# A change to a kernel

A Trainium2 kernel in raw Bass. Each change is traced through the code before it is run; then its result is given, and at the end why.

## The inputs

From the reference program:

~~~python
D_MODEL = 1024
BATCH = 1
SEQ = 256
DEPTH = 2
GRID_W = 64
CTX_LEN = 256
HEAD_DIM = 64
MIX_WIDTH = D_MODEL
N_MIX_HEADS = MIX_WIDTH // HEAD_DIM
N_DIR = 2
RET_HEADS = N_MIX_HEADS // 4
RET_WIDTH = RET_HEADS * HEAD_DIM
RET_CHUNK = 128
GDN_HEADS = N_MIX_HEADS // 4
GDN_WIDTH = GDN_HEADS * HEAD_DIM
GDN_CHUNK = 64
GDN_CONV = 5
SWA_HEADS = N_MIX_HEADS - RET_HEADS - GDN_HEADS
SWA_KV_HEADS = SWA_HEADS // 4
SWA_GROUP = SWA_HEADS // SWA_KV_HEADS
SWA_WIDTH = SWA_HEADS * HEAD_DIM
SWA_KV_WIDTH = SWA_KV_HEADS * HEAD_DIM
WINDOW = 128
ATTN_BLOCK = 128
ROPE_BASE = 10000.0
RET_COLS = 4 * RET_WIDTH
GDN_COLS = 4 * GDN_WIDTH + 2 * N_DIR * GDN_HEADS
SWA_COLS = SWA_WIDTH + 2 * SWA_KV_WIDTH
IN_COLS = RET_COLS + GDN_COLS + SWA_COLS
DENSE_FF = 2816
N_EXPERTS = 8
TOP_K = 2
EXPERT_FF = 3584
MOE_BLOCK = 128
N_DENSE_LAYERS = (DEPTH + 1) // 2
N_MOE_LAYERS = DEPTH // 2
EPS = 1e-6
kernel_name = 'hybrid_retention_deltanet_swa_moe_dit'
~~~

The reference program's inputs, by name, type and shape:

~~~text
x: float32 [1, 256, 1024]
c: float32 [1, 1024]
ctx: float32 [1, 256, 1024]
c_ctx: float32 [1024]
ada_w: float32 [2, 1024, 6144]
ada_b: float32 [2, 6144]
norm1_g: float32 [2, 1024]
w_in: float32 [2, 1024, 2832]
ret_decay: float32 [2, 2, 4]
ret_gn_g: float32 [2, 256]
gdn_conv_w: float32 [2, 5, 768]
gdn_a_log: float32 [2, 2, 4]
gdn_dt_bias: float32 [2, 2, 4]
gdn_norm_g: float32 [2, 64]
swa_sink: float32 [2, 8]
w_out: float32 [2, 1024, 1024]
norm2_g: float32 [2, 1024]
ffn_w1: float32 [1, 1024, 2816]
ffn_w3: float32 [1, 1024, 2816]
ffn_w2: float32 [1, 2816, 1024]
router_w: float32 [1, 1024, 8]
moe_w1: float32 [1, 8, 1024, 3584]
moe_w3: float32 [1, 8, 1024, 3584]
moe_w2: float32 [1, 8, 3584, 1024]
final_g: float32 [1024]
~~~

## The kernel

This version passes the check below. Parts that the changes do not touch are left out, as marked.

~~~python
from contextlib import ExitStack
import numpy as np
import concourse.bass as bass
from concourse import mybir
F32 = mybir.dt.float32
I32 = mybir.dt.int32
ALU = mybir.AluOpType
ACT = mybir.ActivationFunctionType
AX_X = mybir.AxisListType.X
P = 128
D = 1024
DT = D // P
# ... lines 13 to 19 left out
CHUNK = 64
# ... lines 21 to 23 left out
EFF = 3584
EC = EFF // 512
# ... lines 26 to 37 stand in the diff
    _at += _n
NCONST = _at
NEARLY = CONST["head_mean"][0]
# ... lines 41 to 45 left out
def const_table():
    t = np.zeros((P, NCONST), np.float32)
    def put(name, a):
        o, n = CONST[name]
        t[:, o:o + n] = np.asarray(a, np.float32).reshape(P, n)
    r = np.arange(P)
    row, col = r[:, None], r[None, :]
    same = row // CHUNK == col // CHUNK
    put("ident", np.eye(P))
    put("ones", np.ones((P, P)))
# ... lines 56 to 63 stand in the diff
    put("before", row < col)
    put("iota", np.broadcast_to(col, (P, P)))
    lv = [(col // b == row // b + 1) & ((col // b) % 2 == 1) for b in LEVELS]
    put("level0", np.stack(lv, 1))
    put("level1", np.stack([m.T for m in lv], 1))
    j = np.arange(256).reshape(2, P).T[:, :, None]
    i = np.arange(256)[None, None, :]
    put("diff", i - j)
    put("diag2", 1.0 + (i == j))
    put("band", np.where(np.abs(i - j) <= 128, 0.0, NEG))
    n = np.arange(LAT, dtype=np.float32)
    inv = np.float32(10000.0) ** (-np.arange(16, dtype=np.float32) / np.float32(16))
    f = r % 32
    ang = np.where(f[:, None] < 16, (n // 64)[None, :], (n % 64)[None, :]).astype(np.float32) * inv[f % 16][:, None]
    put("cos", np.cos(ang))
# ... lines 79 to 84 stand in the diff
class Ledger:
    def __init__(self, nc, ctx, known):
# ... lines 87 to 92 left out
    def mark(self, name, key, n=1):
        self.count[name] = self.count.get(name, 0) + n
        assert (name, key) not in self.at, (name, key)
# ... lines 96 to 101 left out
    def note(self, name, key, value):
        assert (name, key) not in self.at, (name, key)
# ... lines 104 to 106 left out
def build(nc, A, out, ctab, known):
    ctx = ExitStack()
    with ctx:
        L = Ledger(nc, ctx, known)
        mark, when = L.mark, L.when
        def sb(name, n, dt=F32):
            return ctx.enter_context(nc.sbuf_tensor(name, [P, n], dt))
        ring = sb("ring", NSLOT * SLOT)
        xT = sb("xT", DT * TOK)[:, :].rearrange("p (k n) -> p k n", k=DT)
        hbuf = sb("hT", DT * TOK)
        hT = hbuf[:, :].rearrange("p (k n) -> p k n", k=DT)
        oT = hT
        table = sb("table", NCONST)
        work = sb("work", 6192)
        gates = sb("gates", 2048)
# ... lines 122 to 132 stand in the diff
            o, n = CONST[name]
            return table[:, o:o + n] if i is None else table[:, o + i * P:o + (i + 1) * P]
        ident = const("ident")
        eps = const("eps")
# ... lines 137 to 155 left out
        assert carve.at <= 5 * SLOT
# ... lines 157 to 159 left out
        assert carve.at == 5 * SLOT
# ... lines 161 to 167 left out
        def smk(h, part):
            return grp(smask, 3 * (h % 2) + part)
# ... lines 170 to 191 left out
        sm_at = [0]
        def sml(n):
            sm_at[0] += n
            return small[:, sm_at[0] - n:sm_at[0]]
        ab = sml(64)
        spz, spe, spl = sml(32), sml(32), sml(32)
        gl = sml(32)
# ... lines 199 to 204 left out
        ssq = sml(32)
        mx, nmx, rsm, es, den = (sml(4) for _ in range(5))
# ... lines 207 to 213 stand in the diff
        def rts(n):
            rt_at[0] += n
# ... lines 216 to 221 left out
        itemf = small[:, 352:424]
        items = itemf[:, :].rearrange("p (i u t) -> p i u t", i=3, u=12)
        poolone = sb("poolone", 1)
# ... lines 225 to 228 left out
        condv = cond[:, :].rearrange("p (k n) -> p k n", k=DT)
        loads = []
        where = {}
        def load(key, s, pieces):
            loads.append((key, s, pieces))
            where[key] = s
        def wtile(ap, c0, n):
            return ap[:, c0:c0 + n].rearrange("(k p) n -> p k n", p=P)
        def kslot(s, n=512):
            return slot(s)[:, 0:DT * n].rearrange("p (k n) -> p k n", k=DT)
        def load_ada(l, n, s):
            load(("ada", l, n), s, [(kslot(s), wtile(A["ada_w"][l], n * 512, 512))])
        for l in range(2):
# ... lines 242 to 245 left out
            for n, (name, c0) in enumerate((("gqk", 1024), ("gvz", 1536), ("kvab", None), ("sq", 2064),
                                            ("rqk", 0), ("rvg", 512))):
                v = kslot(n % 3)
# ... lines 249 to 253 left out
            if l == 0:
                for i, (la, n) in enumerate([(0, n) for n in range(4, 12)] + [(1, n) for n in range(12)]):
                    load_ada(la, n, i % 2)
            for n in range(2):
                load(("wo", l, n), n, [(kslot(n), wtile(A["w_out"][l], n * 512, 512))])
# ... lines 259 to 305 left out
        def bank(key):
            return psum[L.noted("bank", key, 0)]
        def full(key):
            return when(f"bank_full{L.noted('bank', key, 0)}", key)
        def read(key):
            assert key not in was_read, key
            was_read.add(key)
            return L.sem(f"bank_read{L.noted('bank', key, 0)}"), 1
        def drained(key):
            return L.sem(f"bank_read{L.noted('bank', key, 0)}"), L.noted("turn", key, 1)
# ... lines 316 to 329 left out
        def _(sp):
# ... lines 331 to 353 left out
            def expert(item, e):
# ... lines 355 to 357 left out
                for n, (kind, c) in enumerate(STREAM):
# ... lines 359 to 368 left out
                    else:
                        dst = kslot(s)
                        src = (w1e if kind == "w1" else w3e)[:, :, c * 512:(c + 1) * 512]
                    sp.dma_start(dst, src).then_inc(moe_slot_full[s], 16)
            with sp.Fori(0, EXPERTS) as e:
                expert(e, e)
            sp.wait_ge(ints_ready, 1)
            n_over = sp.value_load(ints[0:1, 0:1], min_val=0, max_val=3)
            with sp.Fori(0, ITEMS - EXPERTS) as o:
                with sp.If(o < n_over):
                    e = sp.value_load(ints[0:1, bass.ds(o + 1, 1)], min_val=0, max_val=EXPERTS - 1)
                    expert(o + EXPERTS, e)
# ... lines 381 to 385 left out
        def _(pe):
# ... lines 387 to 392 left out
            def mm(o, w, x, start=True, stop=True):
                return nc.tensor.matmul(o, w, x, start=start, stop=stop)
            def turn(o, x, n=P):
                return nc.tensor.transpose(o, x, ident[0:n, 0:n])
            def turn_vectors(l):
                pe.wait_ge(*when(f"vec_in{l}", l))
                o = product(("vec", l))
                turn(o[:, 0:NVEC], vrows[0:NVEC, l * P:(l + 1) * P], NVEC).then_inc(*filled(("vec", l)))
            pe.wait_ge(*when("early_in", 0))
            turn_vectors(0)
# ... lines 403 to 419 stand in the diff
                        else:
                            ins.then_inc(*filled(key))
                            fill_frees(("ada", l, n), key)
            def ada_turn(l, g):
# ... lines 424 to 430 stand in the diff
                o = product(("ss", n))
                for t in range(lo // P, TT):
# ... lines 433 to 439 stand in the diff
                    ins = mm(o[:, t * P:(t + 1) * P], rstd[:, t:t + 1].to_broadcast([P, P]), ident)
                ins.then_inc(*filled(("rstd", n)))
            def by_channel(key, w, c, x, lo=0, n=None, ks=range(DT), banks=range(8)):
                o = product(key, banks)
                for k in ks:
                    if n is not None:
                        pe.wait_ge(*when("mod", (n, k)))
                    ins = mm(o[:, lo:TOK], w[:, k, c * P:(c + 1) * P], x[:, k, lo:TOK], k == ks[0], k == ks[-1])
                ins.then_inc(*filled(key))
            def by_token(key, w, c0, n, t):
                o = product(key)
                for k in range(DT):
                    ins = mm(o[:, 0:n], hT[:, k, t * P:(t + 1) * P], w[:, k, c0:c0 + n], k == 0, k == DT - 1)
                ins.then_inc(*filled(key))
            def project(l):
                for name in ("gqk", "gvz", "kvab", "sq", "rqk", "rvg"):
# ... lines 456 to 458 left out
                    w = kslot(where[name, l])
# ... lines 460 to 483 left out
            def window(l):
                q0 = 0 if l == 0 else 2
                units = [(h, t) for h in range(8) for t in range(q0, TT)]
                def score(h, t):
# ... lines 488 to 495 left out
                    mm(o[:, 0:nk], sq[p * HD:p * HD + HD, m, t * P:(t + 1) * P], skd[p * HD:p * HD + HD, m // 2, 0:nk]
                       ).then_inc(*filled(("sc", l, h, t)))
                def turn_probs(h, t):
# ... lines 499 to 501 left out
                    for k in range(2 if t < 2 else 4):
                        ins = turn(o[:, k * P:(k + 1) * P], prob(i, 512)[:, k * P:(k + 1) * P])
                    ins.then_inc(*filled(("pt", l, h, t)))
                def values(h, t):
# ... lines 506 to 510 left out
                    o = psum[6 + m % 2]
                    pe.wait_ge(*drained(("pt", l, h, t)))
                    nk = 2 if t < 2 else 4
                    for k in range(nk):
                        ins = mm(o[p * HD:p * HD + HD, t * P:(t + 1) * P], sv[:, k, (h // 4) * HD:(h // 4) * HD + HD],
                                 pT[:, (i % 2) * 512 + k * P:(i % 2) * 512 + (k + 1) * P], k == 0, k == nk - 1)
                    if (p, t) == (1, TT - 1):
                        ins.then_inc(*filled(key))
# ... lines 519 to 526 stand in the diff
                        values(*units[i - 4])
            def retention(l):
# ... lines 529 to 533 left out
                def scores(h):
                    i, p = divmod(h, 2)
                    hp = slice(p * HD, p * HD + HD)
                    for part in range(parts):
                        key = ("rs", l, h, part)
                        o = product(key, range(6))
                        qs = slice(0, CTX) if part == 2 else slice(CTX, TOK)
                        for j in range(2):
                            kt = j if part != 1 else 2 + j
                            ins = mm(o[:, j * 256:(j + 1) * 256], rqk[hp, 2 + i, kt * P:(kt + 1) * P], rqk[hp, i, qs])
                        ins.then_inc(*filled(key))
                def values(h):
# ... lines 546 to 549 left out
                    o = psum[6 + i]
                    for part in range(parts):
                        pe.wait_ge(*drained(("rs", l, h, part)))
                    hp = slice(p * HD, p * HD + HD)
                    hv = slice(h * HD, h * HD + HD)
                    for j in range(2 if l == 0 else 0):
                        mm(o[hp, 0:CTX], rv[:, j, hv], smk(h, 2)[:, j * 256:(j + 1) * 256], j == 0, j == 1)
                    for j in range(4):
                        ins = mm(o[hp, CTX:TOK], rv[:, j, hv], smk(h, j // 2)[:, (j % 2) * 256:(j % 2 + 1) * 256],
# ... lines 559 to 563 left out
                pe.wait_ge(*when("log_decay", l))
                key = ("gsum", l)
# ... lines 566 to 592 stand in the diff
            def delta_prepare(l):
                for c in range(6):
                    pe.wait_ge(*when("conv_silu", (l, c)))
                for t in range(TT):
                    for part, cs in enumerate((range(4), range(4, 6))):
                        key = ("ct", l, t, part)
                        o = product(key)
                        for j, c in enumerate(cs):
# ... lines 601 to 607 stand in the diff
                    o = product(key)
                    for j in range(4):
# ... lines 610 to 619 stand in the diff
                at = 3 * (n % 2) + part
                if at == 0:
# ... lines 622 to 629 left out
                w = kslot(where["wo", l, m // 4])
                for k in ks[at:at + 1 + part]:
                    ins = mm(psum[L.at["bank", ("woe", l, m)]][:, CTX:TOK], w[:, k, (m % 4) * P:(m % 4 + 1) * P],
# ... lines 633 to 635 left out
            def delta(l, d):
                R6 = range(6)
                for t in range(TT):
# ... lines 639 to 641 left out
                    for j in range(4):
                        ins = turn(o[:, j * P:(j + 1) * P], kbuf(t)[:, j * P:(j + 1) * P])
# ... lines 644 to 646 left out
                    for h in range(4):
                        at = 16 * d + 4 * t + h
                        ins = mm(o[:, h * P:(h + 1) * P], gl[:, at:at + 1].to_broadcast([P, P]), const(f"incl{d}"))
# ... lines 650 to 656 stand in the diff
                        o = product(key, R6)
                        hp = slice(p * HD, p * HD + HD)
                        ts = slice(t * P, (t + 1) * P)
                        for i in range(2):
                            ins = mm(o[:, i * P:(i + 1) * P], qkT[hp, 2 + i, ts], grp(gKQ, t)[hp, i * P:(i + 1) * P])
                            if l and t < 2:
                                continue
# ... lines 664 to 670 stand in the diff
                    o = product(key, R6)
                    for h in range(4):
                        ins = turn(o[:, h * P:(h + 1) * P], grp(gTT, t)[:, h * P:(h + 1) * P])
                    ins.then_inc(*filled(key))
                def by_head(key, a, b, t):
                    o = product(key, R6)
                    for h in range(4):
                        hs = slice(h * P, (h + 1) * P)
                        ins = mm(o[:, hs], grp(a, t)[:, hs], grp(b, t)[:, hs])
# ... lines 680 to 695 left out
                for t in range(TT):
# ... lines 697 to 700 left out
                    for h in range(4):
                        i, p = divmod(h, 2)
                        th = grp(gTT, t)[:, h * P:(h + 1) * P]
                        hs = slice(h * HD, h * HD + HD)
# ... lines 705 to 710 stand in the diff
                    key = ("vn", l, d, n)
                    if (l, d, n) == (0, 1, 4):
                        ada_turn(1, 1)
# ... lines 714 to 717 left out
                    for i in range(2):
                        ins = mm(o[cs, i * P:(i + 1) * P], grp(gWU, t)[:, i * P + c * CHUNK:i * P + (c + 1) * CHUNK],
# ... lines 720 to 727 left out
                    for i in range(2 if shown else 0):
                        mm(psum[6 + i][:, cs], state[:, i, :],
                           grp(gKQ, t)[:, (2 + i) * P + c * CHUNK:(2 + i) * P + (c + 1) * CHUNK], True, False)
# ... lines 731 to 734 left out
                    for h in range(4):
                        i, p = divmod(h, 2)
                        hs = slice(h * HD, h * HD + HD)
                        ins = mm(o[p * HD:p * HD + HD, i * HD:(i + 1) * HD], grp(gKD, t, 256)[cs, hs], vnew[cs, hs])
                    ins.then_inc(*filled(key))
                    for h in range(4 if shown else 0):
                        i, p = divmod(h, 2)
                        ins = mm(psum[6 + i][p * HD:p * HD + HD, cs], vnew[:, h * HD:h * HD + HD],
                                 grp(gAtt, t)[:, h * P + c * CHUNK:h * P + (c + 1) * CHUNK], False, True)
# ... lines 744 to 746 left out
            def delta_finish(l):
                for i in range(2):
                    pe.wait_ge(*when("head_square", ("g", l, i)))
                    mm(product(("gvar", l, i), range(6))[:, needed(l):TOK], const("head_mean"), tmpB[:, needed(l):TOK])\
# ... lines 751 to 764 left out
            def out_project(l, lo):
                pe.wait_ge(*when("mixed", l))
                for n in range(2):
                    pe.wait_ge(*weights(("wo", l, n)))
                    for c in range(4):
                        m = 4 * n + c
                        if l == 0 and m < EARLY:
                            for k in (2, 3):
                                ins = mm(psum[L.at["bank", ("wo", 0, m)]][:, :], kslot(where["wo", 0, 0])[:, k, m * P:(m + 1) * P], oT[:, k, :], False, k == 3)
                            ins.then_inc(*filled(("wo", 0, m)))
                            continue
                        by_channel(("wo", l, 4 * n + c), kslot(where["wo", l, n]), c, oT, lo,
# ... lines 777 to 779 left out
            def ffn():
                for half, (f0, f1) in enumerate(FF_PARTS):
                    for f in range(f0, f1):
                        w = kslot(where["up", f - f % 2])
# ... lines 784 to 788 left out
                    for d in range(DT):
                        open_bank(pe, ("fy", half, d), d)
                    for f in range(f0, f1, 4):
# ... lines 792 to 796 left out
                        w = slot(where["down", f])[:, 0:m * D].rearrange("p (q n) -> p q n", q=m)
                        for d in range(DT):
                            for q in range(m):
                                ins = mm(psum[d][:, :], w[:, q, d * P:(d + 1) * P], hidT(f + q - f0),
                                         f == f0 and q == 0, last and q == m - 1)
                            if last:
                                ins.then_inc(*filled(("fy", half, d)))
                        if last:
                            fill_frees(("down", f), ("fy", half, DT - 1))
# ... lines 806 to 812 left out
                pe.wait_ge(phase_done, 4 * k)
            def full_here(key):
# ... lines 815 to 830 stand in the diff
                ada_bank[0] = None
                project(l)
                if l == 0:
                    ada_bank[0] = 5
                window(l)
                retention(l)
# ... lines 837 to 846 stand in the diff
                delta(l, 1)
# ... lines 848 to 854 stand in the diff
                if l == 1:
                    pe.sem_inc(moe_gate_done, EC)
# ... lines 857 to 868 left out
            for t in range(2):
                for k in range(DT):
                    ins = mm(o[:, t * 8:t * 8 + 8], hT[:, k, CTX + t * P:CTX + (t + 1) * P], router[:, k, :],
                             k == 0, k == DT - 1)
            ins.then_inc(*filled(key))
            for t in range(2):
                for q in range(2):
                    key = ("row", t, q)
                    o = product(key)
                    for j in range(4):
                        ins = turn(o[:, j * P:(j + 1) * P], hT[:, 4 * q + j, CTX + t * P:CTX + (t + 1) * P])
# ... lines 880 to 883 left out
            mm(o[:, 0:8], const("before"), sel[:, 0, :])
            mm(o[:, 8:16], const("ones"), sel[:, 0, :], True, False)
            mm(o[:, 8:16], const("before"), sel[:, 1, :], False, True)
            mm(o[:, 16:24], const("ones"), sel[:, 0, :], True, False)
            mm(o[:, 16:24], const("ones"), sel[:, 1, :], False, True).then_inc(*filled(key))
            for b in range(8):
                pe.wait_ge(L.sem(f"bank_read{b}"), uses[b])
            for t in range(2):
                for q in range(2):
                    pe.wait_ge(*drained(("row", t, q)))
            def gather():
                for q in range(2):
                    for j in range(4):
                        for t in range(2):
                            ins = mm(psum[GATHER_BANK[q]][:, j * P:(j + 1) * P],
# ... lines 899 to 979 left out
            for t in range(2):
                for q in range(2):
                    key = ("out", t, q)
                    o = product(key)
                    for j in range(4):
                        ins = turn(o[:, j * P:(j + 1) * P], hT[:, 4 * q + j, CTX + t * P:CTX + (t + 1) * P])
                    ins.then_inc(*filled(key))
        @block.scalar
        def _(act):
            step, settle = stepper(act, "act_step")
            def fn(o, i, f, **kw):
                return nc.scalar.activation(o, i, f, **kw)
            act.dma_start(table[:, 0:NEARLY], ctab[:, 0:NEARLY]).then_inc(*mark("early_in", 0, 16))
            for l in range(2):
# ... lines 994 to 1009 left out
                if l == 0:
                    act.wait_ge(*drained(("vec", 0)))
                    act.wait_ge(*when("cond_zero", 0))
                    fn(condv[:, :, 6:8], VEC[0][:, V_C:V_C + 16].rearrange("p (v k) -> p k v", v=2), ACT.Silu)\
                        .then_inc(*mark("cond", 0))
                for i, src in enumerate((A["ret_decay"][l].rearrange("d h -> (d h)"),
# ... lines 1016 to 1021 left out
            for k in range(1, DT, 2):
                act.wait_ge(*full(("x", k)))
                fn(xT[:, k, :], bank(("x", k))[:, :], ACT.Copy).then_inc(*read(("x", k)))
            def ada_rows(l, g):
# ... lines 1026 to 1032 stand in the diff
                    if n == 4:
                        act.wait_ge(*when("final_residual", k))
# ... lines 1035 to 1038 left out
                fn(root[:, lo // P:TT], bank(("ss", n))[:, lo // P:TT], ACT.Sqrt, bias=eps, scale=1.0 / D)\
# ... lines 1040 to 1042 left out
                if n == 0:
                    ada_rows(0, 0)
# ... lines 1045 to 1053 left out
            def project(l):
                lo = needed(l)
                act.wait_ge(*when("pads", l))
                for c in range(6):
# ... lines 1058 to 1060 left out
                    fn(cin[:, c, s0:2, 2:258], bank(key)[:, s0 * CTX:TOK].rearrange("p (s n) -> p s n", n=CTX),
                       ACT.Copy).then_inc(*read(key))
# ... lines 1063 to 1085 left out
                fn(spl, spe, ACT.Ln, bias=table[:, CONST["ones"][0]:CONST["ones"][0] + 1])\
                    .then_inc(*mark("gate_exps", l))
            def window(l):
                units = [(h, t) for h in range(8) for t in range(0 if l == 0 else 2, TT)]
                def turned(i):
# ... lines 1091 to 1094 left out
                    fn(pT[:, (i % 2) * 512:(i % 2) * 512 + nk], bank(key)[:, 0:nk], ACT.Copy).then_inc(*read(key))
                def out_tile(m):
# ... lines 1097 to 1099 left out
                    fn(oT[:, 4 + m, lo:TOK], bank(key)[:, lo:TOK], ACT.Copy).then_inc(*read(key))
# ... lines 1101 to 1118 left out
            def retention(l):
# ... lines 1120 to 1126 stand in the diff
                    step(fn(m[:, 512:1024], m[:, 512:1024], ACT.Exp))
                    step(fn(m[:, 0:512], const("diff"), ACT.Exp, scale=lgt[:, h:h + 1], bias=l256[:, h:h + 1]))
                    fn(tmpB[:, :], const("diff"), ACT.Exp, scale=ln1[:, h:h + 1], bias=l256[:, 4 + h:5 + h])\
# ... lines 1130 to 1134 left out
                for i in range(2):
                    key = ("ro", l, i)
                    act.wait_ge(*full(key))
                    fn(oraw2[i][:, lo:TOK], bank(key)[:, lo:TOK], ACT.Copy).then_inc(*read(key))
                for i in range(2):
                    act.wait_ge(*drained(("rmean", l, i)))
                    fn(osq2[i][:, lo:TOK], oraw2[i][:, lo:TOK], ACT.Square).then_inc(*mark("head_square", ("r", l, i)))
                for i in range(2):
# ... lines 1143 to 1148 stand in the diff
                    act.wait_ge(*full(key))
                    if t >= 2:
                        act.wait_ge(*when("squares_summed", (l, t - 2)))
                    fn((tmpA, tmpB)[t % 2][:, :], bank(key)[:, :], ACT.Square).then_inc(*mark("qk_square", (l, t)))
                    fn(tok[:, t, 0:512], bank(key)[:, :], ACT.Copy).then_inc(*read(key))
                act.wait_ge(*when("squares_summed", (l, 3)))
                fn(ssq, ssq, ACT.Sqrt, bias=eps).then_inc(*mark("qk_root", l))
                for t in range(TT):
                    key = ("qkt", l, t)
                    act.wait_ge(*full(key))
                    fn(qkT[:, :, t * P:(t + 1) * P], bank(key)[:, :].rearrange("p (c n) -> p c n", c=4), ACT.Copy)\
                        .then_inc(*read(key))
            def delta(l, d):
                def copy_out(key, dst):
                    act.wait_ge(*full(key))
                    fn(dst, bank(key)[:, :], ACT.Copy).then_inc(*read(key))
                for t in range(TT):
                    copy_out(("kq", l, d, t), grp(gKQ, t))
                for t in range(TT):
                    act.wait_ge(*when("decay_masked", (l, d, t)))
# ... lines 1169 to 1174 stand in the diff
                for t in range(TT):
                    copy_out(("wu", l, d, t), grp(gWU, t))
            def delta_finish(l):
                lo = needed(l)
                for i in range(2):
# ... lines 1180 to 1186 left out
                    fn(tmpA[:, lo:TOK], bank(("gvar", l, i))[:, lo:TOK], ACT.Sqrt, bias=eps).then_inc(*read(("gvar", l, i)))
# ... lines 1188 to 1193 left out
            def phase_leave():
                step(fn(one[:, 0:1], eps, ACT.Copy))
# ... lines 1196 to 1199 left out
            for l in range(2):
                norm(2 * l)
                project(l)
                window(l)
                retention(l)
# ... lines 1205 to 1212 stand in the diff
                delta(l, 1)
                if l == 0:
                    ada_rows(1, 1)
                delta_finish(l)
                if l == 0:
                    ada_rows(1, 2)
# ... lines 1219 to 1227 left out
            fn(one[:, 0:1], eps, ACT.Copy).then_inc(*mark("route_exp", 0))
            for t in range(2):
                for q in range(2):
                    key = ("row", t, q)
                    act.wait_ge(*full(key))
                    fn(hrow[:, t, q * 512:(q + 1) * 512], bank(key)[:, :], ACT.Copy).then_inc(*read(key))
            def rows_out(q):
                fn(hg[:, 4 * q:4 * q + 4, :], psum[GATHER_BANK[q]][:, :].rearrange("p (k n) -> p k n", k=4),
                   ACT.Copy).then_inc(moe_rows_ready, 1)
            def item(u):
                def turned(c):
                    act.wait_ge(moe_turned, u * EC + (c + 2))
                    act.wait_ge(moe_down_done, u * EC + (EC if c < 2 else EC + c - 1))
                    fn(mhT[:, (c % 2) * 512:(c % 2) * 512 + 512], psum[4][:, :], ACT.Copy).then_inc(moe_hidT_ready, 1)
                for c in range(EC):
                    act.wait_ge(moe_gate_done, u * EC + (EC + c + 1))
                    act.wait_ge(moe_hid_ready, u * EC + max(c, 1))
                    fn((tmpA, tmpB)[c % 2][:, :], psum[c % 2][:, :], ACT.Silu).then_inc(moe_silu_ready, 1)
                    if c == 0:
                        act.wait_ge(moe_spread, u + 1)
                        fn(spread, psum[3][:, 0:256], ACT.Copy).then_inc(moe_spread_ready, 1)
# ... lines 1249 to 1277 left out
        def _(dve):
# ... lines 1279 to 1282 left out
            v.memset(cond[:, :], 0.0).then_inc(*mark("cond_zero", 0))
# ... lines 1284 to 1290 left out
            def ada(l, g):
                key = ("adaT", l, g)
                dve.wait_ge(*full(key))
                dve.wait_ge(*drained(("vec", l)))
                ms = slice(16 * g, 16 * g + 16)
                v.tensor_tensor(modv[l][:, ms, :].rearrange("p (j c) v -> p j c v", j=4),
                                bank(key)[:, 0:32].rearrange("p (c j v) -> p j c v", c=4, j=4),
                                VEC[l][:, ms].rearrange("p (j c) -> p j c", j=4).unsqueeze(3)
                                .broadcast_to([P, 4, 4, 2]), ALU.add).then_inc(*read(key))
                dve.wait_ge(*drained(key))
                if g != 1:
                    w = g // 2
                    m = modv[l][:, 24 * w + 8:24 * w + 16, :]
                    gain = VEC[l][:, V_N2 if w else V_N1:][:, 0:8].unsqueeze(2).broadcast_to([P, 8, 2])
                    v.scalar_tensor_tensor(out=m, in0=m, scalar=1.0, in1=gain, op0=ALU.add, op1=ALU.mult)\
                        .then_inc(*mark("scales", (l, w)))
# ... lines 1307 to 1429 left out
            def retention(l):
                def args(h):
                    m = dec(h)
                    step(v.tensor_scalar(tmpA[:, :], const("diff"), lsum[:, h:h + 1], 0.0, ALU.mult, ALU.min))
                    settle()
                    v.scalar_tensor_tensor(out=m[:, 512:1024], in0=const("diff"), scalar=ln1[:, h:h + 1],
# ... lines 1436 to 1444 left out
                for h in range(4):
                    m = dec(h)
                    dve.wait_ge(*when("decays_exp", (l, h)))
                    step(v.tensor_tensor(m[:, 512:1024], m[:, 512:1024], const("diag2"), ALU.mult))
# ... lines 1449 to 1456 left out
                    for part in range(2 if l else 3):
                        key = ("rs", l, h, part)
                        dve.wait_ge(*full(key))
                        v.scalar_tensor_tensor(out=smk(h, part), in0=bank(key)[:, :], scalar=SCALE,
# ... lines 1461 to 1468 stand in the diff
                        for p in range(2):
# ... lines 1470 to 1493 left out
            def delta_prepare(l):
# ... lines 1495 to 1508 left out
                for t in range(TT):
                    dve.wait_ge(*drained(("ct", l, t, 0)))
                    x = tok[:, t, 0:512].rearrange("p (h n) -> p h n", n=HD)
                    v.tensor_tensor(x, x, ssq[:, 8 * t:8 * t + 8].unsqueeze(2).broadcast_to([P, 8, HD]), ALU.mult)\
                        .then_inc(*mark("qk_unit", (l, t)))
            def delta(l, d):
                for t in range(TT):
# ... lines 1516 to 1518 left out
                    v.tensor_tensor(grp(gP1, t).rearrange("p (h n) -> p h n", h=4),
                                    bank(key)[:, :].rearrange("p (h n) -> p h n", h=4),
                                    gcs[:, at:at + 4].unsqueeze(2).broadcast_to([P, 4, P]), ALU.subtract)\
                        .then_inc(*read(key))
                for t in range(TT):
                    dve.wait_ge(*when("decay_ready", (l, d, t)))
                    for p in range(2):
                        key = ("kkqk", l, d, t, p)
                        dve.wait_ge(*full(key))
                        for j, dst in enumerate((gAT,) if l and t < 2 else (gAT, gAtt)):
# ... lines 1529 to 1535 left out
                for t in range(TT):
                    dve.wait_ge(*when("NT", (l, d, 0, t)))
                    v.tensor_tensor(grp(gTT, t).rearrange("p (h n) -> p h n", h=4),
                                    ident.unsqueeze(1).broadcast_to([P, 4, P]),
                                    grp(gNT, t).rearrange("p (h n) -> p h n", h=4), ALU.subtract)\
                        .then_inc(*mark("TT_first", (l, d, t)))
                for lv in range(1, 6):
                    for t in range(TT):
                        for name, dst in (("TP", gT), ("TTP", gTT)):
# ... lines 1545 to 1549 left out
                                dve.wait_ge(*(drained(("T0", l, d, t)) if name == "TP" else when("TT_first", (l, d, t))))
                            else:
# ... lines 1552 to 1557 stand in the diff
                v.memset(state[:, :, :], 0.0).then_inc(*mark("state_zero", (l, d)))
                for n, (t, c) in enumerate(steps(d)):
                    cs = slice(c * CHUNK, (c + 1) * CHUNK)
# ... lines 1561 to 1577 left out
                    if (l, d, n) == (0, 1, 4):
                        ada(1, 1)
# ... lines 1580 to 1618 left out
            def ffn():
                for half, (f0, f1) in enumerate(FF_PARTS):
# ... lines 1621 to 1625 left out
                    for k in range(DT):
                        if half:
                            dve.wait_ge(*drained(("fy", 0, k)))
                        residual(0, ("fy", half, k), k, 40, 0)
                        if half and k >= 2:
# ... lines 1631 to 1637 left out
            for l in range(2):
# ... lines 1639 to 1644 left out
                retention(l)
                phase_leave()
# ... lines 1647 to 1653 stand in the diff
                delta(l, 1)
                delta_finish(l)
                if l == 0:
                    ada(1, 2)
# ... lines 1658 to 1672 left out
            ex = const("expert")
            step(v.tensor_tensor(less, ex.unsqueeze(1).broadcast_to([P, 8, 8]),
                                 ex.unsqueeze(2).broadcast_to([P, 8, 8]), ALU.is_lt))
# ... lines 1676 to 1678 left out
            for t in range(2):
                a = lgts[:, t, :].unsqueeze(1).broadcast_to([P, 8, 8])
                b = lgts[:, t, :].unsqueeze(2).broadcast_to([P, 8, 8])
# ... lines 1682 to 1700 left out
            step(v.tensor_tensor(wexp, wexp, wsum.unsqueeze(2).broadcast_to([P, 2, 8]), ALU.mult))
# ... lines 1702 to 1715 left out
                    v.tensor_scalar(dst[:, t * P:(t + 1) * P], const("iota"), itemf[:, t:t + 1],
                                    itemf[:, 24 * i + t:24 * i + t + 1], ALU.is_equal, ALU.mult)\
# ... lines 1718 to 1756 left out
            def item(u):
                for c in range(EC):
# ... lines 1759 to 1761 left out
                    v.tensor_tensor(hid[:, (c % 2) * 512:(c % 2) * 512 + 512], (tmpA, tmpB)[c % 2][:, :],
                                    psum[2 + c % 2][:, :], ALU.mult).then_inc(moe_hid_ready, 1)
# ... lines 1764 to 1769 left out
                                v.tensor_scalar(dst[:, t * P:(t + 1) * P], const("iota"),
                                                itemf[:, bass.ds(u * 2 + (t + 2), 1)],
                                                itemf[:, bass.ds(u * 2 + (t + 2 + 24 * i), 1)],
                                                ALU.is_equal, ALU.mult).then_inc(moe_picks, 1)
# ... lines 1774 to 1776 left out
                v.tensor_copy(yrow[:, 0:512], psum[6][:, :]).then_inc(moe_y_half, 1)
                dve.wait_ge(moe_y_half, u + 1)
                v.tensor_copy(yrow[:, 512:1024], psum[7][:, :]).then_inc(moe_y_ready, 1)
# ... lines 1780 to 1914 left out
~~~

## The check

Each version is built for the chip and then run in the instruction-level simulator with its race detector on. The run must end, and the outputs must be finite and agree with the reference within bounds. A version can fail by a data race, a semaphore race, a deadlock, NaN or inf, wrong values, a read of memory that it has not written, or a refusal by the build. The simulator fills memory that was never written with NaN and refuses most reads of bytes that still belong to an earlier tile.

## Change 1, to the kernel above

~~~diff
--- before.py
+++ after.py
@@ -26,12 +26,13 @@
 ITEMS = EXPERTS + 3
 NEG = -1e30
 SLOT = 4096
+COND = 38
 NSLOT = 7
 LEVELS = (1, 2, 4, 8, 16, 32)
 CONST = {}
 _at = 0
-for _name, _n in (("ident", P), ("ones", P), ("eps", 1), ("expert", 8), ("head_mean", P), ("incl0", P), ("incl1", P), ("half0", P),
-                  ("half1", P), ("neg0", P), ("neg1", P), ("before", P), ("iota", P), ("same", P),
+for _name, _n in (("ident", P), ("ones", P), ("eps", 1), ("expert", 8), ("fold", 8), ("head_mean", P), ("incl0", P), ("incl1", P), ("half0", 1),
+                  ("half1", 1), ("neg0", P), ("neg1", P), ("before", P), ("iota", P), ("same", P),
                   ("level0", 6 * P), ("level1", 6 * P), ("diff", 512), ("diag2", 512),
                   ("band", 512), ("cos", LAT), ("sin", LAT)):
     CONST[_name] = (_at, _n)
@@ -56,8 +57,8 @@
     put("head_mean", (row // HD == col // HD) / HD)
     put("incl0", same & (row <= col))
     put("incl1", same & (row >= col))
-    put("half0", np.broadcast_to(row < CHUNK, (P, P)))
-    put("half1", np.broadcast_to(row >= CHUNK, (P, P)))
+    put("half0", row < CHUNK)
+    put("half1", row >= CHUNK)
     put("same", same)
     put("neg0", np.where(same & (col >= row), 0.0, NEG))
     put("neg1", np.where(same & (col <= row), 0.0, NEG))
@@ -79,6 +80,7 @@
     put("sin", np.sin(ang) * np.where(r % 64 < 32, -1.0, 1.0)[:, None])
     put("eps", np.full((P, 1), EPS))
     put("expert", np.broadcast_to(np.arange(8), (P, 8)))
+    put("fold", row % 32 == np.arange(8)[None, :])
     return t
 def needed(l):
     return 0 if l == 0 else CTX
@@ -122,11 +124,11 @@
         tmpA, tmpB = sb("tmpA", 512), sb("tmpB", 512)
         vecT = sb("vecT", 2 * P)
         mods = [sb(f"mods{l}", 96) for l in range(2)]
-        cond = sb("cond", DT * 14)
+        cond = sb("cond", DT * COND)
         arow = sb("arow", 512)
         one = sb("one", 1)
         rows = sb("rows", 64)
-        small = sb("small", 720)
+        small = sb("small", 600)
         ints = sb("ints", 4, I32)
         psum = [ctx.enter_context(nc.psum_tensor(f"bank{i}", [P, 512], F32)) for i in range(8)]
         def const(name, i=None):
@@ -207,7 +209,7 @@
         lgt, lsum, l256, ln1, ealog = sml(8), sml(4), sml(8), sml(4), sml(8)
         sink8 = sml(8)
         root, rstd = sml(TT), sml(TT)
-        assert sm_at[0] <= 720, sm_at
+        assert sm_at[0] <= 600, sm_at
         router = sb("router", 64)[:, :].rearrange("p (k e) -> p k e", k=DT)
         rt = small[:, 0:352]
         rt_at = [0]
@@ -403,17 +405,19 @@
             ada_at = [0]
             def ada(count):
                 for _ in range(count):
-                    l, n, k = ada_at[0] // (12 * DT), ada_at[0] // DT % 12, ada_at[0] % DT
+                    l, n, half = ada_at[0] // 24, ada_at[0] // 2 % 12, ada_at[0] % 2
                     ada_at[0] += 1
                     g, j = divmod(n, 4)
                     key = ("ada", l, g)
-                    if (j, k) == (0, 0):
+                    if (j, half) == (0, 0):
                         open_bank(pe, key, 5)
-                    if k == 0:
+                    if half == 0:
                         pe.wait_ge(*weights(("ada", l, n)))
-                    ins = mm(psum[5][0:8, :], condv[:, k, 6 - 2 * j:14 - 2 * j], kslot(where["ada", l, n])[:, k, :],
-                             (j, k) == (0, 0), (j, k) == (3, DT - 1))
-                    if k == DT - 1:
+                    for c in range(4):
+                        k = 4 * half + c
+                        ins = mm(psum[5][32 * c:32 * c + 32, :], condv[:, k, 6 - 2 * j:38 - 2 * j],
+                                 kslot(where["ada", l, n])[:, k, :], (j, half) == (0, 0), (j, half) == (3, 1))
+                    if half:
                         if j < 3:
                             ins.then_inc(*mark("ada_slot_used", (l, n)))
                             L.note("released", ("ada", l, n), ("ada_slot_used", (l, n)))
@@ -424,7 +428,7 @@
                 pe.wait_ge(*drained(("ada", l, g)))
                 o = product(("adaT", l, g), range(6))
                 for c in range(4):
-                    ins = turn(o[:, 8 * c:8 * c + 8], arow[0:8, c * P:(c + 1) * P], 8)
+                    ins = mm(o[:, 8 * c:8 * c + 8], arow[:, c * P:(c + 1) * P], const("fold"))
                 ins.then_inc(*filled(("adaT", l, g)))
             def norm(n, lo=0):
                 pe.wait_ge(*when("squares_added", (n, DT - 1)))
@@ -433,7 +437,7 @@
                     ins = mm(o[:, t:t + 1], squares(n)[:, 0, t * P:(t + 1) * P], const("ones")[:, 0:1])
                 ins.then_inc(*filled(("ss", n)))
                 if n == 0:
-                    ada(2)
+                    ada(1)
                 pe.wait_ge(*when("inverse_root", n))
                 o = product(("rstd", n))
                 for t in range(lo // P, TT):
@@ -519,8 +523,6 @@
                 for i in range(len(units) + 4):
                     if i < len(units):
                         score(*units[i])
-                    if l == 0 and i < 4 * DT:
-                        ada(1)
                     if 0 <= i - 3 < len(units):
                         turn_probs(*units[i - 3])
                     if 0 <= i - 4 < len(units):
@@ -566,27 +568,26 @@
                 o = product(key, range(6))
                 for d in range(2):
                     mm(o[:, 16 * d:16 * d + 16], const(f"incl{d}"), gl[:, 16 * d:16 * d + 16])
-                for j, name in enumerate(("same", "half0", "half1")):
-                    ins = mm(o[:, 32 + 32 * j:64 + 32 * j], const(name), gl)
+                mm(o[:, 32:64], const("same"), gl)
+                for j, name in enumerate(("half0", "half1")):
+                    ins = mm(o[:, 64 + 32 * j:96 + 32 * j], const(name).to_broadcast([P, P]), gl)
                 ins.then_inc(*filled(key))
                 for h in range(4 + 1):
                     if h < 4:
                         scores(h)
-                    if l == 0:
-                        ada(2)
-                    if h == 1 and l == 0:
-                        ada_turn(0, 1)
+                    if l == 0 and h < 4:
+                        ada(1)
                     if h >= 1:
                         values(h - 1)
                 for i in range(2):
                     if l == 0:
-                        ada(2)
+                        ada(1)
                     pe.wait_ge(*drained(("ro", l, i)))
                     mm(product(("rmean", l, i), range(6))[:, lo:TOK], const("head_mean"), oraw2[i][:, lo:TOK])\
                         .then_inc(*filled(("rmean", l, i)))
                 for i in range(2):
                     if l == 0:
-                        ada(2)
+                        ada(1)
                     pe.wait_ge(*when("head_square", ("r", l, i)))
                     mm(product(("rvar", l, i), range(6))[:, lo:TOK], const("head_mean"), osq2[i][:, lo:TOK])\
                         .then_inc(*filled(("rvar", l, i)))
@@ -601,7 +602,7 @@
                             ins = turn(o[:, j * P:(j + 1) * P], acc2[:, c, t * P:(t + 1) * P])
                         ins.then_inc(*filled(key))
                 if l == 0:
-                    ada(7)
+                    ada(2)
                 for t in range(TT):
                     key = ("qkt", l, t)
                     pe.wait_ge(*when("qk_unit", (l, t)))
@@ -610,10 +611,10 @@
                         ins = turn(o[:, j * P:(j + 1) * P], tok[:, t, j * P:(j + 1) * P])
                     ins.then_inc(*filled(key))
                 if l == 0:
-                    ada(2)
+                    ada(1)
             def between(l, d, n, part):
                 if l == 0:
-                    ada((2 if d else 3, 2)[1 - part])
+                    ada(1 if part or (d and n >= 4) else 0)
                     return
                 ks = (0, 1, 4, 5, 6, 7)
                 m = 4 * d + n // 2
@@ -650,7 +651,7 @@
                     ins.then_inc(*filled(key))
                 for t in range(TT):
                     if l == 0 and t:
-                        ada(2 if d == 0 else 4)
+                        ada(1)
                     pe.wait_ge(*drained(("kq", l, d, t)))
                     for p in range(2):
                         key = ("kkqk", l, d, t, p)
@@ -664,7 +665,7 @@
                             ins = mm(o[:, (2 + i) * P:(3 + i) * P], qkT[hp, 2 + i, ts], qkT[hp, i, ts])
                         ins.then_inc(*filled(key))
                 if l == 0:
-                    ada(2 if d == 0 else 4)
+                    ada(1)
                 for t in range(TT):
                     key = ("T0", l, d, t)
                     pe.wait_ge(*when("TT_first", (l, d, t)))
@@ -705,6 +706,8 @@
                         mm(o[p * HD:p * HD + HD, i * P:(i + 1) * P], grp(gRW, t, 256)[:, hs], th)
                         ins = mm(o[:, 256 + h * HD:256 + h * HD + HD], th, grp(gRU, t, 256)[:, hs])
                     ins.then_inc(*filled(key))
+                if (l, d) == (0, 0):
+                    ada_turn(0, 2)
                 pe.wait_ge(*when("state_zero", (l, d)))
                 for n, (t, c) in enumerate(steps(d)):
                     cs = slice(c * CHUNK, c * CHUNK + CHUNK)
@@ -815,16 +818,16 @@
                 return L.sem(f"bank_full{L.at['bank', key]}"), L.at[f"bank_full{L.at['bank', key]}", key]
             pe.wait_ge(*when("cond", 0))
             ada_bank[0] = 5
-            ada(DT)
+            ada(2)
             pe.wait_ge(*when("x_in", 3))
             for k in range(DT):
                 o = product(("x", k))
                 for t in range(TT):
                     ins = turn(o[:, t * P:(t + 1) * P], xin[:, t * D + k * P:t * D + (k + 1) * P])
                 ins.then_inc(*filled(("x", k)))
-            ada(2 * DT)
+            ada(4)
             norm(0)
-            ada(DT - 2)
+            ada(1)
             ada_turn(0, 0)
             pe.wait_ge(*when("table_in", "all"))
             for l in range(2):
@@ -837,10 +840,10 @@
                 phase_leave(("rvar", l, 1))
                 delta_prepare(l)
                 if l == 0:
-                    ada(5)
+                    ada(1)
                 phase_enter(2 * l + 1)
                 if l == 0:
-                    ada_turn(0, 2)
+                    ada_turn(0, 1)
                 delta(l, 0)
                 if l == 0:
                     ada_turn(1, 0)
@@ -848,7 +851,7 @@
                 delta_finish(l)
                 if l == 0:
                     ada_turn(1, 2)
-                    assert ada_at[0] == 24 * DT
+                    assert ada_at[0] == 48
                 phase_leave(("gvar", l, 1))
                 phase_enter(2 * l + 2)
                 ada_bank[0] = None
@@ -1026,7 +1029,7 @@
                 act.wait_ge(*full(("ada", l, g)))
                 if (l, g) != (0, 0):
                     act.wait_ge(*full(("adaT", l if g else 0, (g - 1) % 3)))
-                fn(arow[0:8, :], bank(("ada", l, g))[0:8, :], ACT.Copy).then_inc(*read(("ada", l, g)))
+                fn(arow[:, :], bank(("ada", l, g))[:, :], ACT.Copy).then_inc(*read(("ada", l, g)))
             def norm(n, lo=0):
                 l, w = divmod(n, 2)
                 for k in range(DT):
@@ -1120,7 +1123,6 @@
                 lo = needed(l)
                 if l == 0:
                     act.wait_ge(*when("table_in", "all"))
-                    ada_rows(0, 1)
                 for h in range(4):
                     act.wait_ge(*when("decay_args", (l, h)))
                     m = dec(h)
@@ -1143,6 +1145,8 @@
                     act.wait_ge(*full(("rvar", l, i)))
                     fn(odev2[i][:, lo:TOK], bank(("rvar", l, i))[:, lo:TOK], ACT.Sqrt, bias=eps)\
                         .then_inc(*read(("rvar", l, i)))
+                if l == 0:
+                    ada_rows(0, 1)
             def delta_prepare(l):
                 for t in range(TT):
                     key = ("ct", l, t, 0)
@@ -1169,6 +1173,8 @@
                     fn(grp(gP1, t), grp(gP1, t), ACT.Exp).then_inc(*mark("decay_ready", (l, d, t)))
                 for t in range(TT):
                     copy_out(("T0", l, d, t), grp(gT, t))
+                if (l, d) == (0, 0):
+                    ada_rows(0, 2)
                 for v in range(1, 6):
                     for t in range(TT):
                         copy_out(("P1", l, d, v, t), grp(gP1, t))
@@ -1205,8 +1211,6 @@
                 phase_leave()
                 delta_prepare(l)
                 phase_enter(2 * l + 1)
-                if l == 0:
-                    ada_rows(0, 2)
                 delta(l, 0)
                 if l == 0:
                     ada_rows(1, 0)
@@ -1461,8 +1465,6 @@
                                                in1=m[:, 0:512] if part == 0 else m[:, 512:1024],
                                                op0=ALU.mult, op1=ALU.mult).then_inc(*read(key))
                     dve.wait_ge(*drained(("rs", l, h, 1 if l else 2)))
-                    if (l, h) == (0, 0):
-                        ada(0, 1)
                     if h == 0:
                         dve.wait_ge(*when("gate_sums_exp", l))
                         step(v.tensor_tensor(bgf, beta, gex[:, 0:32], ALU.mult))
@@ -1552,6 +1554,8 @@
                                 dve.wait_ge(*drained((name, l, d, lv - 1, t)))
                             v.tensor_tensor(grp(dst, t), grp(dst, t), bank(key)[:, :], ALU.subtract)\
                                 .then_inc(*read(key))
+                if (l, d) == (0, 0):
+                    ada(0, 2)
                 if d:
                     dve.wait_ge(*drained(("su", l, 0, 7)))
                 step(v.memset(vnew, 0.0))
@@ -1647,7 +1651,7 @@
                 delta_prepare(l)
                 phase_enter(2 * l + 1)
                 if l == 0:
-                    ada(0, 2)
+                    ada(0, 1)
                 delta(l, 0)
                 if l == 0:
                     ada(1, 0)
~~~

### Trace

1. The hunks in order.
- Constants: `COND = 38`; new eight-column `fold`; `half0`/`half1` shrink from 128 columns to 1, with matching `put` lines.
- Buffers: `cond` becomes `DT * COND`; `small` and its assertion go from 720 to 600.
- PE `ada`: one unit is now half a weight tile, four matmuls into partitions `32 * c` of bank 5.
- `ada_turn`: four transposes become matmuls of all 128 `arow` partitions with `fold`.
- `norm`, `window`, `retention`, `delta_prepare`, `between`, `delta` and the main sequence get new `ada` counts. `ada_turn(0, 1)` moves to the start of delta, and `ada_turn(0, 2)` into `delta(0, 0)` after `wu`.
- `gsum`: `half0`/`half1` are read through `to_broadcast`.
- ACT: `arow` is copied whole; `ada_rows(0, 1)` goes to the end of retention and `ada_rows(0, 2)` to after the `T0` copies.
- DVE: `ada(0, 1)` goes to before `delta(0, 0)`, and `ada(0, 2)` to after the level loop.

2. Constants. The order is ident 0, ones 128, eps 256, expert 257, fold 265, head_mean 273. `NEARLY = CONST["head_mean"][0]` is 273, so the early DMA `table[:, 0:NEARLY]` carries `fold`, and PE waits `when("early_in", 0)` before any product. `put("fold", row % 32 == np.arange(8)[None, :])` gives 128 by 8, and `row < CHUNK` gives 128 by 1; both fit the `reshape(P, n)`. The first `gsum` comes after `pe.wait_ge(*when("table_in", "all"))`. Another reader of `half0` in left-out lines cannot be seen.

3. Space. `cond` grows 304 - 112 = 192 floats. The table changes by 8 - 254 = -246, and `small` by -120. The net is 174 floats less per partition. Does the tighter `assert sm_at[0] <= 600` hold? Printed allocations are 64 + 96 + 32 + 32 + 20 + 32 + 8 + 8 = 292, and lines 199 to 204 are left out, so the total cannot be formed. The fixed views `small[:, 0:352]` and `small[:, 352:424]` fit in 600.

4. Stationary operand of `ada`. `condv[:, k, 6 - 2 * j:38 - 2 * j]` has 32 columns. For j=0 it is 6:38, with the condition in local columns 0 and 1; for j=1 it is 4:36, local 2 and 3; for j=3 it is 0:32, local 6 and 7. The last index, 37, is inside the row of 38. The other columns come from `v.memset(cond[:, :], 0.0)`, which ACT waits on through `cond_zero` before writing 6:8; PE waits on `cond`. Nothing unwritten is read.

5. The products. At half 0, c=0..3 takes k=0..3; at half 1, k=4..7. Quadrant c therefore holds k=c plus k=4+c in row 2j+v, and each k occurs once. M=32 at output partitions 0, 32, 64 and 96 is a column tile of the array, which the Trainium skill (TensorE, packing small matmuls) allows at exactly those starts, with K=128. N=512 fp32 is one bank.

6. Does the start flag of c=1 wipe the sum of c=0? At (j, half) = (0, 0) all four matmuls have start true. The Trainium skill's PSUM page gives the zero region as the bank by the quadrants written, and calls groups in different quadrants of one bank independent. So each start clears only its own 32 partitions. Unit 1, with start false, then adds. For j=1 the row 0 and 1 weights are zero, so zero is added there. At (3, 1) all four stop. No other product takes bank 5 meanwhile, as far as `ada_bank[0] = 5` and the printed `open_bank` show; `product` itself is left out. All 128 partitions by 512 columns are written before ACT copies them.

7. Fold. `mm(o[:, 8c:8c+8], arow[:, c*P:(c+1)*P], const("fold"))` gives out[m, r] as the sum of `arow[p, cP+m]` over p with p % 32 = r. That is the sum over the four quadrants of row r = 2j+v, the layout the old transpose gave and the one DVE views as `c=4, j=4`, v=2. Rows 8 to 31 of each quadrant are finite zeros and meet zero in `fold`. Each start overwrites disjoint columns; bits are cleared but data remains.

8. The `gsum` change. A `[P, 1]` column broadcast to `[P, P]` as stationary gives lhsT[k, m] = half0[k], the same matrix as before. The form is used already in `rstd[:, t:t + 1].to_broadcast([P, P])`. Output columns are 32:64, 64:96 and 96:128 as before, and the last matmul carries the increment.

9. Counting units, 8 per group.
- Start: 2 + 4 + 1 + 1 = 8, so (0,0) is complete before `ada_turn(0, 0)`.
- Retention: 4 for h=0..3, 2 at `rmean`, 2 at `rvar` gives 16, so (0,1) is complete before the last `rvar` matmul.
- Prepare 2 + 1, main 1: 20. In `delta(0, 0)` t=1,2,3 give 3, plus 1: 24, so (0,2) is complete before `T0`.
- Are there 8 `between` calls per part? The old counts give 96 + 8 + 8·5 + 16 + 8·4 = 192 = `24 * DT`, which confirms it with no unseen `ada`.
- d=0: 8 units, 32, (1,0) complete before `ada_turn(1, 0)`.
- d=1: 4 before `T0` gives 36; n=0..3 one each gives 40, so (1,1) is complete before `ada_turn(1, 1)` at n=4; n=4..7 two each gives 48. The assertion holds.

10. Weight slots. The release is on the last matmul of half 1 (c=3) through `ada_slot_used`, or on `filled(key)` for j=3. The Trainium skill states that matmuls complete in program order, concurrent tiles included, so this covers all eight matmuls of the tile. The wait for the weights sits at half 0. Load order and slots are unchanged.

11. Can group (0,1) cycle? ACT at the end of retention waits `full(("ada", 0, 1))`, which PE fills before `rvar` 1. It also waits `full(("adaT", 0, 0))`, long done. PE next opens bank 5 for (0,2) in `delta_prepare` and needs this ACT read, which comes before ACT's own `delta_prepare`. `ada_turn(0, 1)` waits the same read, and DVE's `ada(0, 1)` stands at the matching place before `delta`. No cycle.

12. Group (0,2). PE fills it before `T0`. ACT takes it after the `T0` copies, with `full(("adaT", 0, 1))` met before delta, so the earlier reads of `arow` are finished. PE does `ada_turn(0, 2)` after `wu`. Does DVE block PE there? DVE waits for `adaT` after its last level subtraction. PE's remaining work before the turn is `wu`, whose bank is copied by ACT; the waits for `gRW`/`gRU` are left out, but nothing printed on DVE between the level loop and `state_zero` writes them. PE then waits `state_zero`, which DVE gives after `ada(0, 2)`; PE fills `adaT` before that wait. The orders match.

13. Groups of layer 1. (1,0) opens at n=0 part 1, with `ada_rows(0, 2)` already done. `ada_rows(1, 0)` waits `adaT(0, 2)`, filled before the steps. (1,1) opens in `delta(0, 1)` at t=1 and needs `ada_rows(1, 0)`, which ACT does before its `delta(l, 1)`. (1,2) opens in n=4 and needs `ada_rows(1, 1)`; ACT reaches that after its `wu` copies, and group (1,1) is filled in n=3. All close.

14. Moved results. `ada(0, 1)` writes `modv` 16:32 and `ada(0, 2)` writes 32:48 plus `scales` (0,1). Both are DVE work finished in program order before `delta_finish`; the attention residual and `norm(1)` come after the delta. Their exact waits are left out, but the keys `adaT` and `scales` keep their names and are marked once each.

15. Weighing. No fault is found in the printed lines. The riskiest new access is the set of four open groups in bank 5; it closes on the per-quadrant zero region and on `fold` summing p % 32. Remaining doubt lies in the unseen sum of `small` against 600 and in any hidden reader of `half0`. The forecast is a pass.

Verdict before the run: it passes the check (chance of passing: 87 in 100).

### Result

The version passed the check. It also gave the right result on a Trainium2 chip.

## Why change 1 passed

A near version deadlocked:

~~~text
DeadlockException: Deadlock detected!
simulate(): machine quiescent with 21 timeline(s) still parked — deadlock:
  core 0 I-10782: parked on SemWait { wait: SyncWait { sync_type: semaphore, id: 137, ant_name: Some("bank_full0"), wait_mode: sem_ge_imm, wait_value: Some(24), wait_reg: None }, receive_overhead_ns: 35 }
  core 0 I-1351: parked on SemWait { wait: SyncWait { sync_type: semaphore, id: 156, ant_name: Some("bank_read5"), wait_mode: sem_ge_imm, wait_value: Some(6), wait_reg: None }, receive_overhead_ns: 12 }
[cut]
~~~

From that version to this one:

~~~diff
--- before.py
+++ after.py
@@ -1146,4 +1146,6 @@
                     fn(odev2[i][:, lo:TOK], bank(("rvar", l, i))[:, lo:TOK], ACT.Sqrt, bias=eps)\
                         .then_inc(*read(("rvar", l, i)))
+                if l == 0:
+                    ada_rows(0, 1)
             def delta_prepare(l):
                 for t in range(TT):
@@ -1210,6 +1212,4 @@
                 delta_prepare(l)
                 phase_enter(2 * l + 1)
-                if l == 0:
-                    ada_rows(0, 1)
                 delta(l, 0)
                 if l == 0:
~~~

The weakest place is the handover of PSUM bank 5 from ada group (0,1) to (0,2). On TensorE, `delta_prepare` runs `ada(2)` before the `qkt` transposes. The first of these units opens bank 5 and must wait until ScalarE has read group (0,1). In turn, ScalarE's `delta_prepare` waits on `act.wait_ge(*full(key))` for the `qkt` banks, which TensorE fills only afterwards. The passing version puts `ada_rows(0, 1)` at the end of ScalarE's `retention`, before its `delta_prepare`. TensorE has by then issued all 16 units of groups (0,0) and (0,1), the last before the final `rvar` matmul, so the read can proceed.

The near version ran `ada_rows(0, 1)` after `delta_prepare` and `phase_enter`. The message shows I-1351 parked on `bank_read5` at 6, likely TensorE opening the bank for (0,2), and I-10782 on `bank_full0` at 24, a later product that TensorE has not reached. Each engine's queue is in order, so neither TensorE nor ScalarE can reach the other's release. The cycle follows from the order of the waits in the code; the body of `open_bank` is left out. The packed sums also hold: by the PSUM skill page a start flag clears only its bank and the quadrants written, and `fold` adds the four quadrants.

The trace in hindsight. The forecast was right. Step 11 decided it: ScalarE reads (0,1) "before ACT's own `delta_prepare`", exactly the order the near version lacked. Recounted: 8, 16, 20, 24, 32, 36, 40 and 48 units, and 192 for the old code. The pass settles the doubts of step 3 (the `small` total, only 292 of it printed) and step 2 (a hidden reader of `half0`). Steps 3, 6, 12 and 14 rested partly on left-out lines. The chip result was also right.

To carry over. When work that reuses a PSUM bank moves between phases, place the bank's read on the draining engine before any wait of that engine for products the matmul queue issues after reopening the bank.
